# A change to a kernel

A Trainium2 kernel in raw Bass. Each change is traced through the code before it is run; then its result is given, and at the end why.

## The inputs

From the reference program:

~~~python
D_MODEL = 1024
BATCH = 1
SEQ = 1024
DEPTH = 1
CTX_LEN = 256
GRID_W = 64
D_MIX = D_MODEL
D_LRU = D_MIX // 2
LRU_BLOCKS = 8
LRU_BLOCK_W = D_LRU // LRU_BLOCKS
CONV_W = 4
LRU_C = 8.0
GLA_HEADS = 4
D_GLA_V = D_MIX - D_LRU
D_GLA_K = D_GLA_V // 2
GLA_DK = D_GLA_K // GLA_HEADS
GLA_DV = D_GLA_V // GLA_HEADS
GATE_RANK = 16
GATE_TAU = 16.0
GLA_CHUNK = 64
N_EXPERTS = 32
TOP_K = 4
D_EXPERT = D_MODEL
SWIGLU_LIMIT = 7.0
SWIGLU_ALPHA = 1.702
MOE_BLOCK = 128
N_MOD = 6
DEEPNORM_ALPHA = (2.0 * DEPTH) ** 0.25
DEEPNORM_BETA = (8.0 * DEPTH) ** -0.25
LN_EPS = 1e-5
RMS_EPS = 1e-6
SPLIT_SIZES = (D_LRU, D_LRU, D_GLA_K, D_GLA_K, D_GLA_V, D_GLA_V, GATE_RANK)
D_IN = sum(SPLIT_SIZES)
SPLIT_POINTS = tuple(sum(SPLIT_SIZES[:i + 1]) for i in range(len(SPLIT_SIZES) - 1))
kernel_name = "hymba_rglru_gla_moe_dit_layer"
f32 = jnp.float32
~~~

The reference program's inputs, by name, type and shape:

~~~text
x: float32 [1, 1024, 1024]
c: float32 [1, 1024]
ctx: float32 [1, 256, 1024]
c_ctx: float32 [1024]
w_ada: float32 [1, 1024, 6144]
b_ada: float32 [1, 6144]
w_in: float32 [1, 1024, 2576]
conv_w: float32 [1, 4, 512]
conv_b: float32 [1, 512]
lru_wa: float32 [1, 2, 8, 64, 64]
lru_ba: float32 [1, 2, 512]
lru_wx: float32 [1, 2, 8, 64, 64]
lru_bx: float32 [1, 2, 512]
lru_lam: float32 [1, 2, 512]
gla_wa: float32 [1, 2, 16, 256]
gla_ba: float32 [1, 2, 256]
gla_norm_g: float32 [1, 512]
w_out: float32 [1, 1024, 1024]
ln1_g: float32 [1, 1024]
ln1_b: float32 [1, 1024]
w_router: float32 [1, 1024, 32]
b_router: float32 [1, 32]
w_gate: float32 [1, 32, 1024, 1024]
b_gate: float32 [1, 32, 1024]
w_up: float32 [1, 32, 1024, 1024]
b_up: float32 [1, 32, 1024]
w_down: float32 [1, 32, 1024, 1024]
b_down: float32 [1, 32, 1024]
ln2_g: float32 [1, 1024]
ln2_b: float32 [1, 1024]
~~~

## The kernel

This version passes the check below. Parts that the changes do not touch are left out, as marked.

~~~python
import math
from contextlib import ExitStack
import concourse.bass as bass
from concourse import mybir
ALU = mybir.AluOpType
ACT = mybir.ActivationFunctionType
AX_X = mybir.AxisListType.X
F32 = mybir.dt.float32
I32 = mybir.dt.int32
U32 = mybir.dt.uint32
P = 128
BANK = 512
ds = bass.ds
class Chain:
    def __init__(self, eng, sem):
        self.eng, self.sem, self.n = eng, sem, 0
    def link(self, ins):
        self.n += 1
        ins.then_inc(self.sem, 1)
        self.eng.wait_ge(self.sem, self.n)
def layer(nc, x, c, ctx, c_ctx, w_ada, b_ada, w_in, conv_w, conv_b, lru_wa, lru_ba, lru_wx, lru_bx,
          lru_lam, gla_wa, gla_ba, gla_norm_g, w_out, ln1_g, ln1_b, w_router, b_router, w_gate,
          b_gate, w_up, b_up, w_down, b_down, ln2_g, ln2_b, out):
    SEQ, D = x.shape[1], x.shape[2]
    CTX = ctx.shape[1]
    L = SEQ + CTX
    GRID_W = 64
    ROWS = SEQ // GRID_W
    KD = D // P
    NT, NTC = SEQ // P, CTX // P
    D_LRU = conv_w.shape[2]
    JL = D_LRU // P
    DK, DV = 64, 128
    HEADS = (D - D_LRU) // DV
    PAIRS = HEADS // 2
    RANK = gla_wa.shape[2]
    CH = 64
    NCH, NCHC = SEQ // CH, CTX // CH
    NE, TOPK = w_router.shape[2], 4
    ALPHA = 2.0 ** 0.25
    LN_EPS, RMS_EPS = 1e-5, 1e-6
    LIMIT, SWIGLU = 7.0, 1.702
    HT, QR = 64, 32
    QW = D // 4
    MAXJ = NE - 1 + SEQ * TOPK // P
    OUTER, INNER = 16, 4
    assert OUTER * INNER >= MAXJ + 1
    JOBS = OUTER * INNER
    JW = JOBS + 4
    GUP, DNP = 8, 4
    NC = 8
    J_TYP, J_ORD, J_E, J_FIRST, J_LIVE, J_NJ, J_STORED, J_THREE = range(8)
    TROWS = OUTER * INNER + 4
    NOTOKEN = 1 << 20
    segs_all = [(0, 512), (512, 1024), (1024, L)]
    segs_lat = segs_all[:2]
    h2_dram = nc.dram_tensor("h2_rows", [SEQ, D], F32).ap()
    acc_dram = nc.dram_tensor("stream_rows", [SEQ, D], F32).ap()
    tab_dram = nc.dram_tensor("job_table", [P, NC], I32).ap()
    ctxs = ExitStack()
    with ctxs:
        def sb(name, shape, dt=F32):
            return ctxs.enter_context(nc.sbuf_tensor(name, shape, dt))
        def sem(name):
            return ctxs.enter_context(nc.semaphore(name))
# ... lines 66 to 77 left out
        C_C, C_CTX, C_BADA, C_CONVW, C_CONVB = 0, 8, 16, 32, 48
        C_BA, C_BX, C_LAM, C_GBA, C_GN, NPAR = 52, 60, 68, 76, 80, 84
        AW = 45056
        arena = sb("arena", [P, AW])
        def reg(off, *shape):
            n = 1
            for s in shape:
                n *= s
            assert off + n <= AW
            v = arena[:, off:off + n]
            if len(shape) == 2:
                v = v.rearrange("p (a b) -> p a b", a=shape[0])
            if len(shape) == 3:
                v = v.rearrange("p (a b c) -> p a b c", a=shape[0], b=shape[1])
            if len(shape) == 4:
                v = v.rearrange("p (a b c d) -> p a b c d", a=shape[0], b=shape[1], c=shape[2])
            return v
        O_YT, O_XL, O_QT, O_KT, O_V, O_AL, O_U, O_L, O_W, O_Z = (
            0, 8192, 13312, 15360, 17920, 23040, 24320, 34560, 39680, 42752)
        YT = reg(O_YT, KD, SEQ)
        XL = reg(O_XL, JL, L)
        QT = reg(O_QT, PAIRS, SEQ)
        KT = reg(O_KT, PAIRS, L)
        V = reg(O_V, NT + NTC, HEADS * DV)
        AL = reg(O_AL, L)
        wada1 = [reg(off, 2, 4 * BANK) for off in (0, 4096, O_U, O_U + 4096)]
        AS = 2 * P
# ... lines 105 to 111 left out
        WRING = 3
# ... lines 113 to 122 left out
        NSLOT = 2 + NCH
# ... lines 124 to 128 left out
        O_X1 = 24576
# ... lines 130 to 138 left out
        O_RT = o
        o = O_X1 + 18432
        OH = reg(o, NT, TOPK, NE); o += 1024
# ... lines 142 to 184 left out
        CW = D // 4
        tok_g = reg(O_X1 + 18432, 4, JW).bitcast(I32)
        gidx = lw[:, 1808:1812].bitcast(U32)
        slots = masks[:, 0, :].bitcast(F32)
# ... lines 189 to 194 left out
        csil = sb("csil", [P, KD, 2])
        wa_sb = sb("wa_sb", [P, 2, 2 * P])
        decay = sb("decay", [P, 2, 2, NCH + NCHC])
        ssq, rr = par[:, C_BADA:C_BADA + 2 * NT], par[:, C_C:C_C + 2 * NT]
        ring = [reg(2048 * q, 2, D) for q in range(GUP + DNP)]
        o = O_X1 + 8192
        xg = reg(o, D); o += 1024
        xT = reg(o, KD, P); o += 1024
        gb = reg(o, D); o += 1024
        ub = reg(o, D); o += 1024
        sg = reg(o, D); o += 1024
        aT = reg(o, KD, P); o += 1024
        act_rows = reg(O_X1 + 19456, D)
        yb = reg(o, D); o += 1024
        ebias = reg(o, 3, D); o += 3072
        assert o <= AW
        xacc = reg(16384, 2, D)
        brow = adarow[0:1, 0:3, :].rearrange("p a b -> p (a b)")
        mod2 = ada1[:, :, :, :].rearrange("p a b c -> p (a b c)")[:, 0:2 * KD].rearrange("p (s k) -> p s k", s=2)
        fin = reg(0, NT, D)
        ln2r = reg(8192, 2, D)
        lnx = reg(10240, 2, D)
        EARLY = 4
        last_is = reg(O_X1 + 4096, EARLY, P)
        last_tok = lw[:, 620:621]
        psall = ctxs.enter_context(nc.psum_tensor("psall", [P, 8 * BANK], F32))
# ... lines 221 to 223 left out
        FULL = [(0, P, 0, 0, D)]
        HALF = [(HT * j, HT * j + HT, 0, BANK * j, BANK) for j in range(2)]
        QUARTER = [(QR * j, QR * j + QR, BANK, QW * j, QW) for j in range(4)]
        JOB_KINDS = {4: (FULL, 0, D), 3: (HALF + QUARTER, 0, BANK + QW), 2: (HALF, 0, BANK), 1: (QUARTER, BANK, BANK + QW)}
        QUARTER_AT = {1: 0, 3: HT}
# ... lines 229 to 261 left out
        x_scaled, x_stored = sem("x_scaled"), [sem("x_stored0"), sem("x_stored1")]
        iota_ready, top_exp_in, top_exp, tab_stored, tab_ready = (
            sem("iota_ready"), sem("top_exp_in"), sem("top_exp"), sem("tab_stored"), sem("tab_ready"))
        tab_col, moe_clear, mod_turned = sem("tab_col"), sem("moe_clear"), sem("mod_turned")
        y_biased, w_now = sem("y_biased"), sem("w_now")
        d_gu = [sem(f"d_gu{q}") for q in range(GUP)]
        d_dn = [sem(f"d_dn{q}") for q in range(DNP)]
        d_bias, d_bdn, bias_spread, bdn_spread = sem("d_bias"), sem("d_bdn"), sem("bias_spread"), sem("bdn_spread")
        gu_used, dn_used, gu_free = sem("gu_used"), sem("dn_used"), sem("gu_free")
        xg_ready, xT_ready = sem("xg_ready"), sem("xT_ready")
        g_biased, sg_ready, u_clipped, ug_ready, act_ready = (
            sem("g_biased"), sem("sg_ready"), sem("u_clipped"), sem("ug_ready"), sem("act_ready"))
        act_spread, aT_ready = sem("act_spread"), sem("aT_ready")
        y_dve, y_stored, yq_stored, yb_free = sem("y_dve"), sem("y_stored"), sem("yq_stored"), sem("yb_free")
        gidx_ready, sidx_ready = sem("gidx_ready"), sem("sidx_ready")
        d_fin = [sem(f"d_fin{t}") for t in range(NT)]
        d_ln2, ln2_scaled, fin_ready, fin_stored = (
            sem("d_ln2"), sem("ln2_scaled"), sem("fin_ready"), sem("fin_stored"))
        row_mid, row_sq = sem("row_mid"), sem("row_sq")
        JB = 5
        CQ, CK, CV = 2 * D_LRU, 2 * D_LRU + PAIRS * P, 2 * D_LRU + 2 * PAIRS * P
        CG = CV + HEADS * DV
        CA = CG + HEADS * DV
        jobs = []
        tiles = [("conv", j, j * P, P) for j in range(JL)]
# ... lines 287 to 291 left out
        for n, (kind, j, c0, w) in enumerate(tiles):
# ... lines 293 to 301 left out
        NPA, NPV = counts
# ... lines 303 to 317 left out
        last_tile = {n: i for i, (_, _, _, n) in enumerate(jobs) if n is not None}
        def arena_rev(ap, n):
            return ap[:, n - 1::-1]
        def uT_in(n):
            v = ps[4 + n % 4]
            return v[:, :].rearrange("p (r w) -> p r w", w=GRID_W) if n < 16 else v[:, 0:CTX]
        def uT_out(n):
            return colmajor(uT[:, n % 8, 0:SEQ], 8 * (n // 8), 8) if n < 16 else uT[:, n % 8, SEQ:L]
        def grid_half(ap, seg):
            w0, w1 = seg[0] // ROWS, seg[1] // ROWS
            return ap.rearrange("p (r w) -> p w r", w=GRID_W)[:, w0:w1, :]
        def grid_cols(ap, w0, w1):
            return ap.rearrange("p (r w) -> p w r", w=GRID_W)[:, w0:w1, :]
        def half(ap):
            return ap[:, :].rearrange("p (w r) -> p w r", r=ROWS)
        def colmajor(ap, r0, nr):
            return ap.rearrange("p (w r) -> p r w", r=ROWS)[:, r0:r0 + nr, :]
        order = [[NCH + i for i in range(NCHC)] + list(range(NCH)),
                 [NCH + NCHC - 1 - i for i in range(NCHC)] + list(range(NCH))[::-1]]
        def slot(n):
            return n % 2 if n < NCHC else 2 + n - NCHC
        NS = NCHC + NCH
        def settle(eng):
            eng.sem_inc(settled, 1)
        KEY_GROUPS = [(0, [(0, t) for t in range(4)]), (1, [(0, t) for t in range(4, 8)]),
                      (2, [(0, 8), (0, 9), (1, 8), (1, 9)]), (3, [(1, t) for t in range(4)]),
                      (0, [(1, t) for t in range(4, 8)])]
        STATE_GROUPS = [list(range(8)), list(range(8, 16)), list(range(16, NS - 1))]
        def state_at(pr, g, d, n):
            before_ = 2 * sum(len(m) for m in STATE_GROUPS[:g]) + d * len(STATE_GROUPS[g])
            return 2 * pr * (NS - 1) + before_ + STATE_GROUPS[g].index(n) + 1
        def chunked(ap):
            return ap.rearrange("p (a b i) -> p b a i", a=4, b=KD)
        def natural(ap):
            return ap.rearrange("p (b a i) -> p b a i", a=4, b=KD)
        def by_feature(ap):
            return ap.rearrange("p (i b) -> p b i", b=KD)
        def by_block(ap):
            return ap.rearrange("p (b i) -> p b i", b=KD)
        def o_at(T, h):
            return ps[4 + 2 * h + T // 4][:, (T % 4) * P:(T % 4 + 1) * P]
        def total(T):
            return psall[:, 2 * T * BANK:(2 * T + 2) * BANK] if T < EARLY else fin[:, T]
        block = ctxs.enter_context(nc.Block())
        @block.sync
        def _(sp):
            def rows(src, n):
                return src.rearrange("(a b) -> a b", b=P) if n else src
            at = [0]
            def param(ap, n):
                sp.dma_start(prow[at[0]:at[0] + n, :], ap).then_inc(d_par, 16)
                at[0] += n
            param(c[0].rearrange("(a b) -> a b", b=P), 8)
# ... lines 371 to 386 left out
            def proj_tile(n):
                _, _, c0, w = tiles[n]
                if n >= WRING:
                    sp.wait_ge(proj_done, last_tile[n - WRING] + 1)
                sp.dma_start(wring[n % WRING][:, :, 0:w], win_v[:, :, c0:c0 + w]).then_inc(d_win[n % WRING], 16)
            def ada_piece(i):
                if i:
                    sp.wait_ge(ada_summed, i)
                c0 = 2 * D + i * AS
                sp.dma_start(wada2, wada_v[:, :, c0:c0 + AS]).then_inc(d_adaw, 16)
# ... lines 397 to 429 left out
            def gu_pieces(e, u):
                for q in range(GUP):
                    if u is not None:
                        sp.wait_ge(gu_used, GUP * u + (q + 1))
                    w_v = (w_gate, w_up)[q % 2][0].rearrange("e (q c p) n -> e q p c n", c=2, p=P)[:, q // 2]
                    sp.dma_start(ring[q], w_v[ds(e, 1)].rearrange("a p c n -> p (a c) n")).then_inc(d_gu[q], 16)
# ... lines 436 to 455 left out
            def dn_pieces(e, u):
                for q in range(DNP):
                    sp.wait_ge(dn_used, DNP * u + (q + 1))
                    w_v = w_down[0].rearrange("e (p k) n -> e p k n", k=KD)[:, :, 2 * q:2 * q + 2]
                    sp.dma_start(ring[GUP + q], w_v[ds(e, 1)].rearrange("a p c n -> p (a c) n")).then_inc(d_dn[q], 16)
            def bias_rows(e):
                for g, b_v in enumerate((b_gate, b_up)):
                    sp.dma_start(brow[:, g * D:(g + 1) * D], b_v[0][ds(e, 1)]).then_inc(d_bias, 16)
            def down_row(e):
                sp.dma_start(brow[:, 2 * D:3 * D], b_down[0][ds(e, 1)]).then_inc(d_bdn, 16)
# ... lines 466 to 469 left out
            with sp.Fori(0, OUTER) as o4:
                live = sp.value_load(tab[0:1, ds(o4 * (INNER * NC) + J_LIVE, 1)], min_val=0, max_val=1)
                with sp.If(live > 0):
                    with sp.Fori(0, INNER) as i4:
                        u = o4 * INNER + i4
                        nxt = sp.value_load(tab[0:1, ds(u * NC + (2 * NC + J_FIRST), 1)], min_val=0, max_val=1)
                        with sp.If(nxt > 0):
                            e = sp.value_load(tab[0:1, ds(u * NC + (2 * NC + J_E), 1)], min_val=0, max_val=NE - 1)
                            spread = sp.value_load(tab[0:1, ds(u * NC + (NC + J_ORD), 1)], min_val=16, max_val=16 * NE)
                            sp.wait_ge(bias_spread, spread)
                            settle(sp)
                            bias_rows(e)
                            gu_pieces(e, u)
                        now = sp.value_load(tab[0:1, ds(u * NC + (NC + J_FIRST), 1)], min_val=0, max_val=1)
                        with sp.If(now > 0):
                            ed = sp.value_load(tab[0:1, ds(u * NC + (NC + J_E), 1)], min_val=0, max_val=NE - 1)
                            with sp.If(u > 0):
                                spread = sp.value_load(tab[0:1, ds(u * NC + J_ORD, 1)], min_val=16, max_val=16 * NE)
                                sp.wait_ge(bdn_spread, spread)
                                settle(sp)
                            down_row(ed)
# ... lines 491 to 540 left out
        def down(pe, kind, u, order_):
            pe.wait_ge(aT_ready, u + 1)
            pe.wait_ge(y_biased, u + 1)
            sweeps = {4: ("full",), 3: ("half", "quarter"), 2: ("half",), 1: ("quarter",)}[kind]
            for sweep in sweeps:
                for k in range(KD):
# ... lines 547 to 564 left out
                    if k % 2 and sweep == sweeps[-1]:
                        mm.then_inc(dn_used, 1)
        def by_kind(eng, t, what):
            with eng.If(t > 2):
                with eng.If(t > 3):
                    what(4)
                with eng.Else():
                    what(3)
                eng.nop()
            with eng.Else():
                with eng.If(t == 2):
                    what(2)
                with eng.If(t == 1):
                    what(1)
                eng.nop()
        def job_row(eng, regs, row):
            eng.reg_load(regs, tab[0:1, ds(row * NC, len(regs))])
        def typ_of(eng, reg):
            return eng.snap(reg, min_val=0, max_val=4)
        def ord_of(eng, reg, bounded):
            eng.reg_alu(bounded, reg, 16, ALU.max)
            return eng.snap(bounded, min_val=16, max_val=16 * NE)
        @block.tensor
        def _(pe):
# ... lines 589 to 599 left out
            def turn_ada():
                pe.wait_ge(arow1_ready, 4)
                for q in range(2 * KD):
                    j, m = q // 4, q % 4
                    r = slice(32 * j, 32 * j + 2)
                    mm = pe.transpose(ps[j][:, 2 * m:2 * m + 2], arow1[r, m * P:(m + 1) * P], ident[r, r])
                mm.then_inc(arow1_out, 1)
# ... lines 607 to 633 left out
            for what, i in plan:
# ... lines 635 to 647 left out
                if what == "ada":
# ... lines 649 to 652 left out
                    pe.wait_ge(ada_summed, i)
                    pe.wait_ge(lru_sig, min(3 * i + 3, 12 * JL))
                    pe.matmul(ps[7][:, CTX:CTX + AS], ones[:, :], ada_sum, start=True, stop=True).then_inc(ada2_mm, 1)
                if what == "z":
# ... lines 657 to 683 left out
            def turn_keys(pr):
                pe.wait_ge(qk_decayed, 4 * pr + 4)
                for g, (bank, group) in enumerate(KEY_GROUPS):
                    if g == 4:
                        pe.wait_ge(ke_ready, 5 * pr + 1)
                    for c, (d, t) in enumerate(group):
                        mm = pe.transpose(ps[bank][:, c * P:(c + 1) * P], gLA[:, d, t * P:(t + 1) * P], ident[:, :])
                    mm.then_inc(ke_turned, 1)
# ... lines 692 to 704 left out
            def scores(pr, T):
                if T >= 2:
                    pe.wait_ge(sc_ready, 2 * (NT * pr + T - 1))
                for d in range(2):
                    for h in range(2):
                        mm = pe.matmul(ps[2 * (T % 2) + h][:, d * P:(d + 1) * P],
                                       gK[pr][64 * h:64 * h + 64, d, T * P:(T + 1) * P],
                                       gQ[pr][64 * h:64 * h + 64, d, T * P:(T + 1) * P], start=True, stop=True)
                mm.then_inc(sc_mm, 1)
# ... lines 714 to 729 left out
            def mix(pr):
                pe.wait_ge(s_ready, 2 * (pr + 1) * (NS - 1))
                scores(pr, 0)
                for T in range(NT):
                    if T + 1 < NT:
                        scores(pr, T + 1)
                    outputs(pr, T)
            def turn_outputs(pr):
                for T in range(NT):
                    pe.wait_ge(on_act, NT * pr + 4 * (T // 4) + 4)
                    if pr:
                        pe.wait_ge(on_dve, 4 * (T // 4) + 4)
                    for h in range(2):
                        mm = pe.transpose(o_at(T, h), gN[:, T, h, :], ident[:, :])
                    mm.then_inc(on_turned, 1)
# ... lines 745 to 762 left out
            def ranks(T):
                pe.wait_ge(sel_ready, T + 1)
                if T:
                    pe.matmul(ps[7][:, T * NE:(T + 1) * NE], ones[:, :], Mc[:, T - 1, :], start=True, stop=False,
                              skip_group_check=True)
                pe.matmul(ps[7][:, T * NE:(T + 1) * NE], tri[:, :], Mx[:, T, :], start=(T == 0), stop=True,
                          skip_group_check=True).then_inc(rank_mm, 1)
            def out_lru(t):
                if t >= 2:
                    pe.wait_ge(y_gated, 2 * (t - 1))
                for s in range(2):
                    for k in range(JL):
                        pe.matmul(ps[2 * (t % 2) + s][:, :], YT[:, k, t * P:(t + 1) * P],
                                  wout[:, k, s * BANK:(s + 1) * BANK], start=(k == 0), stop=False)
            def out_gla(t):
                for s in range(2):
                    for k in range(JL, KD):
                        mm = pe.matmul(ps[2 * (t % 2) + s][:, :], YT[:, k, t * P:(t + 1) * P],
                                       wout[:, k, s * BANK:(s + 1) * BANK], start=False, stop=(k == KD - 1))
                    mm.then_inc(out_mm, 1)
            def turn_rows(T):
                pe.wait_ge(x1_ready, T + 1)
                if T >= 1:
                    pe.wait_ge(h2T_ready, 2 * T)
                for k in range(KD):
                    mm = pe.transpose(ps[4 + k // 4][:, (k % 4) * P:(k % 4 + 1) * P],
                                      X1[:, T, k * P:(k + 1) * P], ident[:, :])
                    if k % 4 == 3:
                        mm.then_inc(h2_turned, 1)
            def first_rows(T):
                pe.wait_ge(list_in, T + 1)
                pe.matmul(ps[0][:, 0:TOPK], first_is[:, T, :], id1[:, T, :], start=(T == 0), stop=(T == NT - 1),
                          skip_group_check=True).then_inc(list_mm, 1)
            def logits(T):
                if T == 0:
                    pe.wait_ge(d_rt, 32)
                pe.wait_ge(h2T_ready, 2 * T + 2)
                if T >= 1:
                    pe.wait_ge(sel_ready, T)
                for k in range(KD):
                    mm = pe.matmul(ps[6][:, 0:NE], h2T[:, k, :], wrt[:, k, :],
                                   start=(k == 0), stop=(k == KD - 1))
                mm.then_inc(logit_mm, 1)
                if T >= 1:
                    ranks(T - 1)
# ... lines 808 to 860 left out
            pe.wait_ge(tab_ready, 16)
            typ_p, ord_p, typ_c, ord_c, typ_n, ord_n, wait_p, wait_c = (
                pe.alloc_register(f"pe_{n}") for n in ("typ_p", "ord_p", "typ_c", "ord_c", "typ_n", "ord_n", "wait_p", "wait_c"))
            job_row(pe, [typ_p, ord_p], 1)
            job_row(pe, [typ_c, ord_c], 2)
            t0, o0 = typ_of(pe, typ_p), ord_of(pe, ord_p, wait_p)
            by_kind(pe, t0, lambda kind: gate_up(pe, kind, 0, o0, 0, KD // 2))
            job_lists()
            by_kind(pe, t0, lambda kind: gate_up(pe, kind, 0, o0, KD // 2, KD))
            with pe.Fori(0, OUTER) as o4:
                with pe.If(typ_of(pe, typ_p) + typ_of(pe, typ_c) > 0):
                    with pe.Fori(0, INNER) as i4:
                        u = o4 * INNER + i4 + 1
                        with pe.If(typ_of(pe, typ_p) + typ_of(pe, typ_c) > 0):
                            t, on_ = typ_of(pe, typ_c), ord_of(pe, ord_c, wait_c)
                            by_kind(pe, t, lambda kind: gate_up(pe, kind, u, on_, 0, KD))
                            tp, op_ = typ_of(pe, typ_p), ord_of(pe, ord_p, wait_p)
                            job_row(pe, [typ_n, ord_n], u + 2)
                            by_kind(pe, tp, lambda kind: down(pe, kind, u, op_))
# ... lines 880 to 883 left out
            def sum_rows(T, w, rows, first):
                for h in range(2):
                    mm = pe.matmul(ps[2 * T + h], w, rows[:, h * BANK:(h + 1) * BANK], start=first, stop=not first)
                return mm
# ... lines 888 to 897 left out
        def _(act):
# ... lines 899 to 904 left out
            for j in (0, 2):
                act.copy(arow1[32 * j:32 * j + 2, :], ps[1][32 * j:32 * j + 2, :]).then_inc(arow1_ready, 1)
            act.wait_ge(ada1_ready, 1)
            for n in range(0, 24, 2):
# ... lines 909 to 913 left out
            def logit_size(pr, d):
                n = 3 * (2 * pr + d)
                if pr:
                    act.wait_ge(qk_decayed, 4 * pr)
                gbias = par[:, C_GBA + d * PAIRS + pr:C_GBA + d * PAIRS + pr + 1]
                for b, (s0, s1) in enumerate(segs_all):
                    act.wait_ge(z_min, n + b + 1)
                    act.activation(gBC[d][:, s0:s1], ps[JB + b][:, 0:s1 - s0], ACT.Abs, bias=gbias).then_inc(z_abs, 1)
            def log_term(pr, d):
                n = 2 * pr + d
                act.wait_ge(z_abs, 3 * n + 3)
                act.activation(gBC[d], gBC[d], ACT.Exp, scale=-1.0).then_inc(z_log, 1)
                act.wait_ge(z_log, 2 * n + 1)
                act.activation(gBC[d], gBC[d], ACT.Ln, bias=1.0).then_inc(z_log, 1)
            def decays(pr, d):
                n = 2 * pr + d
                act.wait_ge(cum_step, 8 if pr else 2 * n + 2)
                act.activation(gQ[pr][:, d], gBC[d][:, 0:SEQ], ACT.Exp, scale=1.0 / 16).then_inc(eq_act, 1)
                act.activation(gK[pr][:, d], gBC[d][:, 0:SEQ], ACT.Exp, scale=-1.0 / 16).then_inc(eq_act, 1)
                act.wait_ge(ends_in, 2 * n + 2)
                act.activation(gLA[:, d], gLA[:, d], ACT.Exp, scale=1.0 / 16).then_inc(ends_exp, 1)
                act.activation(decay[:, pr, d], decay[:, pr, d], ACT.Exp, scale=1.0 / 16).then_inc(ends_exp, 1)
            act.wait_ge(cl_ready, 2)
            for what, i in plan:
# ... lines 938 to 971 left out
                else:
# ... lines 973 to 982 left out
                    elif by_act[i]:
                        act.wait_ge(proj_done, i + 1)
                        if kind == "v":
                            act.copy(V[:, j, :], src[:, :]).then_inc(proj_act, 1)
                        elif kind == "gate":
                            ng = 2 * j + seg[0] // BANK
# ... lines 989 to 994 left out
            def keys_out(pr):
                for g, (bank, group) in enumerate(KEY_GROUPS):
                    act.wait_ge(ke_turned, 5 * pr + g + 1)
                    if pr and g == 0:
                        act.wait_ge(s_ready, 2 * (NS - 1))
                    for d in sorted({d for d, _ in group}):
                        c = [i for i, (e, _) in enumerate(group) if e == d]
                        t = [group[i][1] for i in c]
                        mm = act.copy(gKT[:, d, t[0]:t[-1] + 1, :],
                                      ps[bank][:, c[0] * P:(c[-1] + 1) * P].rearrange("p (a b) -> p a b", b=P))
                    mm.then_inc(ke_ready, 1)
            def squares(pr, T):
                act.wait_ge(o_mm, NT * pr + 4 * (T // 4) + 4)
                if pr and T == 0:
                    act.wait_ge(rms_root, 1)
                    act.wait_ge(on_turned, NT)
                for h in range(2):
                    mm = act.activation(gN[:, T, h, :], o_at(T, h),
                                        ACT.Square, accum_out=ssq[:, 2 * T + h:2 * T + h + 1])
                mm.then_inc(ssq_ready, 1)
            def root(pr):
                act.wait_ge(ssq_ready, NT * (pr + 1))
                if pr:
                    act.wait_ge(rr_ready, pr)
                act.activation(ssq[:, :], ssq[:, :], ACT.Sqrt, scale=1.0 / DV, bias=eps_rms[:, :]).then_inc(rms_root, 1)
            def scaled(pr, T, h):
                return act.activation(gN[:, T, h, :], o_at(T, h),
                                      ACT.Copy, scale=rr[:, 2 * T + h:2 * T + h + 1])
# ... lines 1023 to 1044 left out
            def std(n):
                act.wait_ge(var_ready, n + 1)
                act.activation(small[:, 48:49], small[:, 13:14], ACT.Sqrt, bias=eps_ln[:, :]).then_inc(std_ready, 1)
            act.wait_ge(mod_turned, 1)
            act.copy(mod2, ps[6][:, 2 * NE:2 * NE + 4 * KD].rearrange("p (s k a) -> p s k a", s=2, a=2)[:, :, :, 0]).then_inc(ada1_ready, 1)
            std(0)
            for T in range(NT):
# ... lines 1052 to 1057 left out
                for b in range(2 if T + 1 < NT else 1):
                    act.wait_ge(h2_turned, 2 * T + b + 1)
                    if b == 0 and T:
                        act.wait_ge(logit_mm, T)
                    for k in range(4 * b, 4 * b + 4):
                        mm = act.activation(h2T[:, k, :], ps[4 + b][:, (k % 4) * P:(k % 4 + 1) * P], ACT.Identity,
                                            bias=mod2[:, 0, k:k + 1], scale=mod2[:, 1, k:k + 1])
                    mm.then_inc(h2T_ready, 1)
                if T + 1 < NT:
                    std(T + 1)
            act.wait_ge(top_exp_in, 1)
            act.activation(ev, ev, ACT.Exp).then_inc(top_exp, 1)
            def spread(u, kind):
                act.wait_ge(act_ready, u + 1)
                if kind == 1:
                    act.nop().then_inc(act_spread, 1)
                    return
                if kind == 4:
                    moves = [(t, a, QW * a) for t in range(4) for a in range(4)]
                else:
                    moves = [(t, 2 * j + h, QW * h) for t in range(2) for j in range(2) for h in range(2)]
                for t, a, c in moves:
                    of = QR * t + (0 if kind == 4 else HT * (a // 2))
                    mm = act.copy(by_block(act_rows[QR * a:QR * a + QR, QW * t:QW * t + QW]),
                                  by_feature(ub[of:of + QR, c:c + QW]))
                mm.then_inc(act_spread, 1)
            act.wait_ge(tab_ready, 16)
            typ_p, typ_c = (act.alloc_register(f"act_{n}") for n in ("typ_p", "typ_c"))
            act.reg_mov(typ_p, 0)
            job_row(act, [typ_c], 1)
            with act.Fori(0, OUTER) as o4:
                with act.If(typ_of(act, typ_p) + typ_of(act, typ_c) > 0):
                    with act.Fori(0, INNER) as i4:
                        u = o4 * INNER + i4
                        with act.If(typ_of(act, typ_p) > 0):
                            by_kind(act, typ_of(act, typ_p), lambda kind: spread(u, kind))
                            act.nop()
                        with act.If(typ_of(act, typ_c) > 0):
                            act.wait_ge(g_biased, u + 1)
                            act.activation(sg, gb, ACT.Sigmoid, scale=SWIGLU).then_inc(sg_ready, 1)
                        act.reg_mov(typ_p, typ_c)
                        job_row(act, [typ_c], u + 2)
                    act.nop()
            def row_total(T):
                if T < EARLY:
                    act.wait_ge(half_mm, 3 + T)
                else:
                    act.wait_ge(d_fin[T], 16)
                act.activation(lnx[:, 0], total(T), ACT.Copy, accum_out=ln_sum[:, T:T + 1]).then_inc(row_mid, 1)
            def row_mean(T):
                act.wait_ge(row_mid, 2 * T - 1)
                act.activation(ln_neg[:, T:T + 1], ln_sum[:, T:T + 1], ACT.Copy, scale=-1.0 / D).then_inc(row_mid, 1)
            def row_squares(T):
                act.wait_ge(row_mid, 2 * T)
                act.activation(lnx[:, 1], total(T), ACT.Square, bias=ln_neg[:, T:T + 1],
                               accum_out=ln_sq[:, T:T + 1]).then_inc(row_sq, 1)
            def row_std(T):
                act.wait_ge(row_sq, T)
                act.activation(ln_std[:, T:T + 1], ln_sq[:, T:T + 1], ACT.Sqrt, scale=1.0 / D, bias=eps_ln[:, :]).then_inc(std_ready, 1)
# ... lines 1117 to 1128 left out
        def _(dve):
# ... lines 1130 to 1169 left out
            def logit_min(pr, d):
                n = 3 * (2 * pr + d)
                gbias = par[:, C_GBA + d * PAIRS + pr:C_GBA + d * PAIRS + pr + 1]
                for b, (s0, s1) in enumerate(segs_all):
                    dve.wait_ge(z_mm, n + b + 1)
                    dve.tensor_scalar(gZ[pr][:, d, s0:s1], ps[JB + b][:, 0:s1 - s0], gbias, 0.0, ALU.add, ALU.min).then_inc(z_min, 1)
            def cumulate(pr, d):
                n = 2 * pr + d
# ... lines 1178 to 1195 left out
            def decayed(pr, d):
                n = 2 * pr + d
                dve.wait_ge(eq_act, 2 * n + 1)
                dve.tensor_tensor(gQ[pr][:, d], gQ[pr][:, d], QT[:, pr], ALU.mult)
                dve.wait_ge(eq_act, 2 * n + 2)
                dve.tensor_tensor(gK[pr][:, d], gK[pr][:, d], KT[:, pr, 0:SEQ], ALU.mult).then_inc(qk_decayed, 1)
                dve.wait_ge(ends_exp, 2 * n + 1)
                dve.tensor_tensor(gLA[:, d], gLA[:, d], KT[:, pr], ALU.mult).then_inc(qk_decayed, 1)
# ... lines 1204 to 1319 left out
            def causal(pr, T):
                dve.wait_ge(sc_mm, NT * pr + T + 1)
                if T >= 2 or pr:
                    dve.wait_ge(o_mm, NT * pr + T - 1)
                if T < 2 and not pr:
                    dve.wait_ge(gla_const, 2)
                for h in range(2):
                    dve.copy_predicated(gSc[:, T % 2, h], masks[:, :, :],
                                        ps[2 * (T % 2) + h][:, 0:2 * P].rearrange("p (d b) -> p d b", d=2)).then_inc(sc_ready, 1)
            def invert(pr):
                dve.wait_ge(rms_root, pr + 1)
                if pr:
                    dve.wait_ge(on_act, NT)
                dve.reciprocal(rr[:, :], ssq[:, :]).then_inc(rr_ready, 1)
            def gate_outputs(pr):
                for T in range(NT):
                    dve.wait_ge(on_turned, NT * pr + 4 * (T // 4) + 4)
                    for h in range(2):
                        H = 2 * pr + h
                        yv = YT[:, JL + H].rearrange("p (r w) -> p w r", w=GRID_W)[:, 8 * T:8 * T + 8, :]
                        ov = o_at(T, h).rearrange("p (w r) -> p w r", r=ROWS)
                        dve.scalar_tensor_tensor(out=yv, in0=ov, scalar=par[:, C_GN + H:C_GN + H + 1], in1=yv, op0=ALU.mult,
                                                 op1=ALU.mult).then_inc(gla_done, 1)
# ... lines 1343 to 1371 left out
            def stats(v):
                for s in range(2):
                    link(dve.bn_stats(st[:, 6 * s:6 * s + 6], v[:, s * BANK:(s + 1) * BANK]))
                link(dve.bn_aggr(mv, st))
                dve.nop().then_inc(var_ready, 1)
                nstat[0] += 1
                dve.wait_ge(std_ready, nstat[0])
                link(dve.reciprocal(small[:, 49:50], small[:, 48:49]))
# ... lines 1380 to 1397 left out
            def first_ranks(T, done):
                dve.wait_ge(rank_mm, done)
                link(dve.tensor_copy(rank0[:, T:T + 1], ps[7][:, T * NE:T * NE + 1]))
            def first_slots(T):
                dve.tensor_scalar(first_is[:, T, :], slots, rank0[:, T:T + 1], Mx[:, T, 0:1], ALU.is_equal,
                                  ALU.mult).then_inc(list_in, 1)
# ... lines 1404 to 1444 left out
            def weigh(u, kind, order_):
                parts, lo, hi = JOB_KINDS[kind]
                dve.wait_ge(y_dve, u + 1)
                if kind > 1:
# ... lines 1449 to 1454 left out
                dve.wait_ge(yb_free, u + 1)
                for p0, p1, c, b, n in parts:
                    mm = dve.tensor_tensor(yb[p0:p1, c:c + n], psY[p0:p1, c:c + n], ebias[p0:p1, 2, b:b + n], ALU.add)
                mm.then_inc(y_biased, 1)
                dve.wait_ge(w_now, u + 1)
                dve.wait_ge(y_biased, u + 2)
                for p0, p1, c, b, n in parts:
                    mm = dve.scalar_tensor_tensor(out=yb[p0:p1, c:c + n], in0=yb[p0:p1, c:c + n],
                                                  scalar=(wcolq if c else wcol)[p0:p1],
                                                  in1=adarow[p0:p1, 3, b:b + n], op0=ALU.mult, op1=ALU.mult)
                mm.then_inc(y_dve, 1)
            def turn_rows_in():
                dve.transpose(xT.rearrange("p b (t s) -> p t b s", t=4), xg.rearrange("p (t b i) -> p t b i", t=4, b=KD)).then_inc(xT_ready, 1)
            def swiglu(u, kind):
                parts, lo, hi = JOB_KINDS[kind]
                s7 = 1.0 / (1.0 + math.exp(-SWIGLU * LIMIT))
                dve.wait_ge(gu_used, u * GUP + GUP)
                dve.wait_ge(bias_spread, order_)
                for p0, p1, c, b, n in parts:
                    mm = dve.tensor_tensor(gb[p0:p1, c:c + n], psG[p0:p1, c:c + n], ebias[p0:p1, 0, b:b + n], ALU.add)
                mm.then_inc(g_biased, 1)
                for p0, p1, c, b, n in parts:
                    mm = dve.scalar_tensor_tensor(out=ub[p0:p1, c:c + n], in0=psU[p0:p1, c:c + n], scalar=1.0,
                                                  in1=ebias[p0:p1, 1, b:b + n], op0=ALU.add, op1=ALU.add)
                mm.then_inc(gu_free, 1)
                w = slice(lo, hi)
                dve.wait_ge(gu_free, u + 2)
                dve.tensor_scalar(ub[:, w], ub[:, w], 1.0 - LIMIT, 1.0 + LIMIT, ALU.max, ALU.min).then_inc(u_clipped, 1)
                dve.wait_ge(g_biased, u + 1)
                dve.wait_ge(u_clipped, u + 1)
                dve.scalar_tensor_tensor(out=ub[:, w], in0=gb[:, w], scalar=LIMIT, in1=ub[:, w], op0=ALU.min,
                                         op1=ALU.mult).then_inc(ug_ready, 1)
                dve.wait_ge(sg_ready, u + 1)
                dve.wait_ge(ug_ready, u + 1)
                for p0, p1, c, b, n in parts:
                    if p0 == 0:
                        w = slice(c, c + n)
                        out, in0, in1 = ub[:, w], sg[:, w], ub[:, w]
                        if c:
                            out, in0, in1 = by_block(act_rows[:, w]), by_feature(in0), by_feature(in1)
                        mm = dve.scalar_tensor_tensor(out=out, in0=in0, scalar=s7, in1=in1, op0=ALU.min, op1=ALU.mult)
                mm.then_inc(act_ready, 1)
            def turn_act(kind):
                lo, hi = JOB_KINDS[kind][1] // QW, JOB_KINDS[kind][2] // QW
                dve.transpose(aT.rearrange("p b (t s) -> p t b s", t=4)[:, lo:hi],
                              act_rows.rearrange("p (t b i) -> p t b i", t=4, b=KD)[:, lo:hi]).then_inc(aT_ready, 1)
            first_ranks(NT - 1, NT + 1)
            first_slots(NT - 1)
            CNT, NQ, NJ, IJ, JS, NN, IO, ON, T0, T1, PAD, N3, I3 = range(13)
            r = lambda i: rt[:, i]
            ri = lambda i: rt[:, i].bitcast(I32)
            link(dve.tensor_copy(r(CNT), ps[7][:, NT * NE:(NT + 1) * NE]))
            link(dve.memset(r(ON), 1.0))
            def cumulative(dst, src):
                link(dve.tensor_tensor_scan(r(dst), r(ON), r(src), 0.0, ALU.mult, ALU.add))
            dve.wait_ge(list_mm, NT)
            dve.tensor_tensor(first4, ps[0][:, 0:TOPK], quarter_of, ALU.mult).then_inc(list_ready, 1)
            link(dve.tensor_scalar(r(CNT)[:, 0:1], r(CNT)[:, 0:1], 1.0, None, ALU.max))
            link(dve.tensor_scalar(ri(T0), r(CNT), float(QR - 1), None, ALU.add))
            link(dve.tensor_scalar(ri(T1), ri(T0), 5, None, ALU.logical_shift_right))
            link(dve.tensor_copy(r(NQ), ri(T1)))
# ... lines 1516 to 1523 left out
            link(dve.tensor_tensor(r(JS), r(IJ), r(NJ), ALU.subtract))
            link(dve.tensor_scalar(r(NN), r(NQ), 1.0, None, ALU.min))
            cumulative(IO, NN)
            link(dve.tensor_scalar(r(N3), r(PAD), 1.0, None, ALU.is_equal))
            cumulative(I3, N3)
            U = small[:, 16:32]
# ... lines 1530 to 1556 left out
            turn_rows_in()
            dve.nop().then_inc(aT_ready, 1)
            dve.nop().then_inc(act_ready, 1)
            dve.nop().then_inc(y_dve, 2)
            dve.nop().then_inc(y_biased, 2)
# ... lines 1562 to 1600 left out
            for a in range(4):
                q = slice(QR * a, QR * a + QR)
                mm = dve.tensor_scalar(tok_g[q, :, 1:1 + JOBS], chunk_ids[q], 4.0, float(a - 4), ALU.mult, ALU.add)
            link(mm)
# ... lines 1605 to 1614 left out
            for h in range(2):
                q = slice(HT * h, HT * h + HT)
                link(dve.tensor_scalar(ids[q, 1], ids[q, 1], 2.0, float(h), ALU.mult, ALU.add))
            for h in range(4):
                q = slice(QR * h, QR * h + QR)
                link(dve.tensor_scalar(ids[q, 2:4], ids[q, 2:4], 4.0, float(h), ALU.mult, ALU.add))
            link(dve.tensor_tensor(tok_f[:, :, 1:1 + JOBS], ids, gone, ALU.add))
            dve.nop().then_inc(moe_clear, 1)
            dve.wait_ge(tab_ready, 16)
            typ_p, ord_p, typ_c, ord_c, typ_n, ord_n, wait_p, wait_c = (
                dve.alloc_register(f"dve_{n}") for n in ("typ_p", "ord_p", "typ_c", "ord_c", "typ_n", "ord_n", "wait_p", "wait_c"))
            rows_in, rows_n, wait_n = (dve.alloc_register(f"dve_{n}") for n in ("rows_in", "rows_n", "wait_n"))
            dve.reg_mov(typ_p, 0)
            dve.reg_mov(ord_p, 16)
            dve.reg_mov(rows_in, 64)
            job_row(dve, [typ_c, ord_c], 1)
            with dve.Fori(0, OUTER) as o4:
                with dve.If(typ_of(dve, typ_p) + typ_of(dve, typ_c) > 0):
                    with dve.Fori(0, INNER) as i4:
                        u = o4 * INNER + i4
                        tp = typ_of(dve, typ_p)
                        with dve.If(tp > 0):
                            dve.wait_ge(act_spread, u)
                            settle(dve)
                            by_kind(dve, tp, turn_act)
                        job_row(dve, [typ_n, ord_n], u + 2)
                        with dve.If(typ_of(dve, typ_n) > 0):
                            dve.reg_alu(rows_n, typ_n, 16, ALU.mult)
                            dve.reg_alu(rows_in, rows_in, rows_n, ALU.add)
                            dve.reg_alu(wait_n, rows_in, 64, ALU.max)
                            rows_due = dve.snap(wait_n, min_val=64, max_val=64 * JOBS)
                            dve.wait_ge(xg_ready, rows_due)
                            settle(dve)
                            dve.wait_ge(gu_used, u * GUP + GUP)
                            settle(dve)
                            turn_rows_in()
                        order_ = ord_of(dve, ord_c, wait_c)
                        by_kind(dve, typ_of(dve, typ_c), lambda kind: swiglu(u, kind))
                        with dve.If(tp > 0):
                            orderp = ord_of(dve, ord_p, wait_p)
                            with dve.If(typ_of(dve, typ_c) < 1):
                                link(dve.tensor_copy(last_tok, tok_f[:, 0, ds(u, 1)]))
                                for T in range(EARLY):
                                    link(dve.tensor_scalar(last_is[:, T, :], slots, float(P * T), last_tok, ALU.add, ALU.is_equal))
                            by_kind(dve, tp, lambda kind: weigh(u, kind, orderp))
                            dve.nop()
                        for to, of in ((typ_p, typ_c), (ord_p, ord_c), (typ_c, typ_n), (ord_c, ord_n)):
                            dve.reg_mov(to, of)
                    dve.nop()
            dve.wait_ge(d_ln2, 32)
# ... lines 1665 to 1680 left out
        def _(pool):
# ... lines 1682 to 1723 left out
            def gather(col, n, kind):
                pool.tensor_copy(gidx.bitcast(I32).unsqueeze(2), tok_g[:, :, col]).then_inc(gidx_ready, 1)
                pool.wait_ge(gidx_ready, n)
                settle(pool)
                rows_in(kind)
            def rows_in(kind):
                for t in range(kind):
                    pool.indirect_dma_start(out=xg[:, CW * t:CW * (t + 1)], out_offset=None,
                                            in_=h2_dram.rearrange("a (j n) -> (a j) n", n=CW),
                                            in_offset=bass.IndirectOffsetOnAxis(ap=gidx[:, t:t + 1], axis=0)).then_inc(xg_ready, 16)
            def scatter(u, kind):
                if kind > 1:
# ... lines 1736 to 1741 left out
                def add_rows(index, cols, n):
                    to = acc_dram.rearrange("a (j n) -> (a j) n", j=n) if n > 1 else acc_dram
                    return pool.indirect_dma_start(out=to, out_offset=bass.IndirectOffsetOnAxis(ap=index, axis=0),
                                                   in_=yb[:, cols], in_offset=None, bounds_check=n * SEQ - 1,
                                                   oob_is_err=False, compute_op=ALU.add)
                if kind == 4:
                    add_rows(sidx, slice(0, D), 1).then_inc(y_stored, 16)
                if kind == 3:
                    done = pool.value_load(tab[0:1, ds(u * NC + J_THREE, 1)], min_val=16, max_val=16 * NE)
                    add_rows(sidxq, slice(BANK, BANK + QW), 4).then_inc(yq_stored, 16)
                    pool.wait_ge(yq_stored, done)
                    settle(pool)
                if kind in (2, 3):
                    add_rows(sidx, slice(0, BANK), 2).then_inc(y_stored, 16)
                if kind == 1:
                    add_rows(sidxq, slice(BANK, BANK + QW), 4).then_inc(y_stored, 16)
            pool.wait_ge(moe_clear, 1)
            rows_in(4)
# ... lines 1760 to 1769 left out
            def spread_rows():
                pool.partition_broadcast(ebias[:, 0:2].rearrange("p a n -> p (a n)"), brow[:, 0:2 * D]).then_inc(bias_spread, 16)
            def spread_down():
                pool.partition_broadcast(ebias[:, 2], brow[:, 2 * D:3 * D]).then_inc(bdn_spread, 16)
# ... lines 1774 to 1822 left out
_INS = ['x', 'c', 'ctx', 'c_ctx', 'w_ada', 'b_ada', 'w_in', 'conv_w', 'conv_b', 'lru_wa', 'lru_ba', 'lru_wx', 'lru_bx',
        'lru_lam', 'gla_wa', 'gla_ba', 'gla_norm_g', 'w_out', 'ln1_g', 'ln1_b', 'w_router', 'b_router', 'w_gate',
        'b_gate', 'w_up', 'b_up', 'w_down', 'b_down', 'ln2_g', 'ln2_b']
def kernel(**inputs):
# ... lines 1827 to 1832 left out
    for name in _INS:
        a = _np.ascontiguousarray(inputs[name])
        arrays[f"in_{name}_dram"] = a
        args.append(nc.dram_tensor(f"in_{name}_dram", a.shape, _mybir.dt.from_np(a.dtype), kind="ExternalInput").ap())
    args.append(nc.dram_tensor("out_dram", inputs["x"].shape, _mybir.dt.float32, kind="ExternalOutput").ap())
# ... lines 1838 to 1841 left out
~~~

## The check

Each version is built for the chip and then run in the instruction-level simulator with its race detector on. The run must end, and the outputs must be finite and agree with the reference within bounds. A version can fail by a data race, a semaphore race, a deadlock, NaN or inf, wrong values, a read of memory that it has not written, or a refusal by the build. The simulator fills memory that was never written with NaN and refuses most reads of bytes that still belong to an earlier tile. The race detector takes semaphore waits and drains, with what follows from them, as order. Queue order serves between TensorE's matmuls and transposes, except in the row-tile case below; on another engine it does not order a compute instruction's write after an earlier compute instruction's read, whatever the distance. It also counts as data races, when nothing orders them, two engines on one PSUM bank and 32-partition quadrant, reads included; two matmuls from different row tiles of one tiling mode into one bank and quadrant; and two Pool instructions in which different Q7 cores both read or both write the same 16 partitions, the cores being counted from each operand's start partition. A wait on an engine's compute instruction covers its earlier compute instructions. Most reads of SBUF or PSUM bytes last written under another tensor's name are refused, padding included.

## Change 1, to the kernel above

~~~diff
--- before.py
+++ after.py
@@ -204,7 +204,6 @@
         ub = reg(o, D); o += 1024
         sg = reg(o, D); o += 1024
         aT = reg(o, KD, P); o += 1024
-        act_rows = reg(O_X1 + 19456, D)
         yb = reg(o, D); o += 1024
         ebias = reg(o, 3, D); o += 3072
         assert o <= AW
@@ -271,7 +270,7 @@
         xg_ready, xT_ready = sem("xg_ready"), sem("xT_ready")
         g_biased, sg_ready, u_clipped, ug_ready, act_ready = (
             sem("g_biased"), sem("sg_ready"), sem("u_clipped"), sem("ug_ready"), sem("act_ready"))
-        act_spread, aT_ready = sem("act_spread"), sem("aT_ready")
+        aT_ready = sem("aT_ready")
         y_dve, y_stored, yq_stored, yb_free = sem("y_dve"), sem("y_stored"), sem("yq_stored"), sem("yb_free")
         gidx_ready, sidx_ready = sem("gidx_ready"), sem("sidx_ready")
         d_fin = [sem(f"d_fin{t}") for t in range(NT)]
@@ -352,8 +351,6 @@
             return ap.rearrange("p (b a i) -> p b a i", a=4, b=KD)
         def by_feature(ap):
             return ap.rearrange("p (i b) -> p b i", b=KD)
-        def by_block(ap):
-            return ap.rearrange("p (b i) -> p b i", b=KD)
         def o_at(T, h):
             return ps[4 + 2 * h + T // 4][:, (T % 4) * P:(T % 4 + 1) * P]
         def total(T):
@@ -1067,20 +1064,6 @@
                     std(T + 1)
             act.wait_ge(top_exp_in, 1)
             act.activation(ev, ev, ACT.Exp).then_inc(top_exp, 1)
-            def spread(u, kind):
-                act.wait_ge(act_ready, u + 1)
-                if kind == 1:
-                    act.nop().then_inc(act_spread, 1)
-                    return
-                if kind == 4:
-                    moves = [(t, a, QW * a) for t in range(4) for a in range(4)]
-                else:
-                    moves = [(t, 2 * j + h, QW * h) for t in range(2) for j in range(2) for h in range(2)]
-                for t, a, c in moves:
-                    of = QR * t + (0 if kind == 4 else HT * (a // 2))
-                    mm = act.copy(by_block(act_rows[QR * a:QR * a + QR, QW * t:QW * t + QW]),
-                                  by_feature(ub[of:of + QR, c:c + QW]))
-                mm.then_inc(act_spread, 1)
             act.wait_ge(tab_ready, 16)
             typ_p, typ_c = (act.alloc_register(f"act_{n}") for n in ("typ_p", "typ_c"))
             act.reg_mov(typ_p, 0)
@@ -1089,9 +1072,6 @@
                 with act.If(typ_of(act, typ_p) + typ_of(act, typ_c) > 0):
                     with act.Fori(0, INNER) as i4:
                         u = o4 * INNER + i4
-                        with act.If(typ_of(act, typ_p) > 0):
-                            by_kind(act, typ_of(act, typ_p), lambda kind: spread(u, kind))
-                            act.nop()
                         with act.If(typ_of(act, typ_c) > 0):
                             act.wait_ge(g_biased, u + 1)
                             act.activation(sg, gb, ACT.Sigmoid, scale=SWIGLU).then_inc(sg_ready, 1)
@@ -1486,18 +1466,24 @@
                                          op1=ALU.mult).then_inc(ug_ready, 1)
                 dve.wait_ge(sg_ready, u + 1)
                 dve.wait_ge(ug_ready, u + 1)
-                for p0, p1, c, b, n in parts:
-                    if p0 == 0:
-                        w = slice(c, c + n)
-                        out, in0, in1 = ub[:, w], sg[:, w], ub[:, w]
-                        if c:
-                            out, in0, in1 = by_block(act_rows[:, w]), by_feature(in0), by_feature(in1)
-                        mm = dve.scalar_tensor_tensor(out=out, in0=in0, scalar=s7, in1=in1, op0=ALU.min, op1=ALU.mult)
-                mm.then_inc(act_ready, 1)
+                dve.scalar_tensor_tensor(out=ub[:, w], in0=sg[:, w], scalar=s7, in1=ub[:, w], op0=ALU.min,
+                                         op1=ALU.mult).then_inc(act_ready, 1)
+            def turn_part(p0, p1, q0, t, c):
+                return dve.transpose(aT[q0:q0 + p1 - p0, :, QR * t:QR * t + QR],
+                                     by_feature(ub[p0:p1, c:c + QW]))
             def turn_act(kind):
-                lo, hi = JOB_KINDS[kind][1] // QW, JOB_KINDS[kind][2] // QW
-                dve.transpose(aT.rearrange("p b (t s) -> p t b s", t=4)[:, lo:hi],
-                              act_rows.rearrange("p (t b i) -> p t b i", t=4, b=KD)[:, lo:hi]).then_inc(aT_ready, 1)
+                if kind == 4:
+                    for t in range(4):
+                        for a in range(4):
+                            mm = turn_part(QR * t, QR * t + QR, QR * a, t, QW * a)
+                if kind in (2, 3):
+                    for t in range(2):
+                        for a in range(4):
+                            of = HT * (a // 2) + QR * t
+                            mm = turn_part(of, of + QR, QR * a, t, QW * (a % 2))
+                if kind in (1, 3):
+                    mm = turn_part(0, P, 0, 2, BANK)
+                mm.then_inc(aT_ready, 1)
             first_ranks(NT - 1, NT + 1)
             first_slots(NT - 1)
             CNT, NQ, NJ, IJ, JS, NN, IO, ON, T0, T1, PAD, N3, I3 = range(13)
@@ -1634,7 +1620,7 @@
                         u = o4 * INNER + i4
                         tp = typ_of(dve, typ_p)
                         with dve.If(tp > 0):
-                            dve.wait_ge(act_spread, u)
+                            dve.wait_ge(act_ready, u + 1)
                             settle(dve)
                             by_kind(dve, tp, turn_act)
                         job_row(dve, [typ_n, ord_n], u + 2)
~~~

### Trace

1. The hunks, in order.
- `act_rows` (arena, `O_X1 + 19456`) is deleted. The `act_spread` semaphore and `by_block` are deleted.
- ACT loses `spread` and its call in the job loop, so it no longer waits on `act_ready`, copies `ub` to `act_rows`, or increments `act_spread`.
- `swiglu`'s last product now always writes `ub[:, w]`.
- `turn_part` is new. `turn_act` issues 1, 8, 9 or 16 DVE transposes from `ub` into `aT`, with `aT_ready` on the last.
- The DVE loop waits for `act_ready >= u + 1` in place of `act_spread >= u`.

2. Are the index maps the same as before? With `KD = 8` and `QW = 256`, `by_feature(ub[p0:p1, c:c+QW])` has shape [32, 8, 32], and `aT[q0:q0+32, :, 32t:32t+32]` has shape [32, 8, 32].
- Kind 4: the old move put rows 32t, columns 256a, into `act_rows` quadrant a, block t. The new one reads `ub[32t:32t+32, 256a:]` and writes `aT` quadrant a, columns 32t. They are equal.
- Kind 2: for t = 1, a = 3 the old source is `of = 32 + 64 = 96`, column 256. The new one is `HT * (3 // 2) + 32 = 96`, column `QW * 1 = 256`. They are equal.
- Kind 1: the old code transposed `act_rows[:, 512:768]`, so lo = 2, hi = 3. The new one reads `ub[:, 512:768]` and writes block t = 2. They are equal.
- Kind 3 is the union of the last two, t = 0, 1, 2, as before.
The values agree.

3. Is the new final product complete? `w = slice(lo, hi)` was set above it: (0, 1024), (0, 768), (0, 512), (512, 768). In the old loop the parts with `p0 == 0` covered the same columns on all 128 partitions. For kind 1 the columns 512 to 768 of `ub` were written by the four QUARTER parts, and `sg` is written whole by `act.activation(sg, gb, ACT.Sigmoid, ...)`. Nothing unwritten is newly read.

4. Operand legality. Each transpose has one fp32 SBUF input and an SBUF output, with start partitions 0, 32, 64 or 96. Input step 8 along i replaces a contiguous run, and the output step is as in the old call. The Trainium skill describes the DVE transpose as 32x32 blocks; for a block written to another quadrant than it was read from it states no ban. With a single tensor input, the two-input quadrant hang does not arise. This leaves a small doubt about the build, not a finding.

5. Counts for `act_ready`. `dve.nop().then_inc(act_ready, 1)` gives 1 before the loop. `swiglu(0)` in trip 0 gives 2, and `swiglu(u)` gives u + 2. In trip 1 the DVE waits for 2, in trip 5 for 6, in the trip after the last job n - 1 for n + 1. Each is already due from an earlier instruction of the same queue, so there is no hang. The wait also makes the `ub` product complete before the transposes read it, which queue order alone would not do.

6. Counts for `aT_ready`. It starts at 1, and trip u adds one, giving u + 1. PE's `down(pe, kind, u, ...)` waits for `aT_ready >= u + 1`. It is incremented once, on the last transpose of every kind, and completion of the last covers the earlier ones. `aT`'s reuse after the older `down` reads rests on waits in `weigh` and `down`, partly left out; the diff does not move them.

7. ACT's removed waits. The sigmoid of trip u overwrites `sg`, which the product of `swiglu(u - 1)` read. ACT still has `act.wait_ge(g_biased, u + 1)`, and that increment is on a DVE instruction later than the product, so the earlier read is covered.

8. Removed order on `ub`. Who reads `ub` last before the next write? Formerly ACT's `spread`; the DVE's wait on `act_spread` ordered its later `ub` writes after those copies. Now the readers are the transposes in `turn_act`. The next write is in `swiglu(u)` of the same trip: `mm = dve.scalar_tensor_tensor(out=ub[p0:p1, c:c + n], in0=psU[...]...)`. This is a DVE write after a DVE read, and queue order does not count for that. Some wait between them must depend on the transposes.

9. The waits in between, for trip 1 (job 0 turned, job 1 computed).
- `dve.wait_ge(xg_ready, rows_due)`: the rows of job 2, from Pool's gathers. A gather that waited for this trip's `aT_ready` through PE's `down` and `weigh` would wait for `weigh`, which the DVE issues after this very wait, so that chain cannot exist.
- `dve.wait_ge(gu_used, u * GUP + GUP)` with u = 1: 16, reached when PE finishes `gate_up` for job 1. In PE's loop with its u = 1, `gate_up(pe, kind, u, on_, 0, KD)` is issued before `down(pe, kind, u, op_)`, and it is `down` that waits for `aT_ready >= 2`. So `gu_used` = 16 does not imply the transposes are done. `gate_up`'s body is partly left out; nothing printed makes it wait on `aT_ready`.
- `dve.wait_ge(bias_spread, order_)`: bias rows broadcast by Pool for job 1's expert, requested by SP a trip ahead or before the loop. No printed link to `aT_ready`.
- `settle` increments `settled` from the sequencer and waits for nothing. `job_row` and the register operations wait for no datapath instruction either.
- The write of `gb` increments `g_biased`, but the DVE first waits for `g_biased` after the `ub` writes.

10. Could the intervening `turn_rows_in` or the `gb` additions serve by distance? They are DVE instructions on the same queue, and the stated check gives them no ordering role, whatever the distance. `dve.wait_ge(gu_free, u + 2)` comes after the first `ub` writes, too late for them.

11. A contrast in the old text: `act_rows` was also read by a DVE transpose and later written by the DVE for kinds 1 and 3. That write followed `dve.wait_ge(sg_ready, u + 1)`, and ACT's sigmoid followed `g_biased`, an increment later than the transpose. That order was real, but it stands after the `ub` overwrite.

12. Reach. Two consecutive jobs with overlapping `ub` columns suffice: job u - 1 full reads columns 0 to 1024, and job u of any kind writes some of them. Many jobs occur over 4096 token assignments, and trip 1 already shows the pair if job 1's `ub` columns overlap job 0's.

13. Weighing. Values, counts and shapes hold. The cross-quadrant transpose carries a little build risk, met earlier if real, but no printed rule supports it. The unordered pair of a transpose reading `ub` and the `scalar_tensor_tensor` overwriting `ub` follows from the printed waits on every schedule. The forecast is a data race on `ub` in the job loop.

Verdict before the run: it fails with a data race (chance of passing: 13 in 100).

### Result

The version failed with a data race.

~~~text
RaceCondition: Single-core race (core 0)
WRITE(arena) without proper synchronization with prior op READ(arena) which is DVE instruction #760, but this WRITE is only synchronized with DVE instructions through #759.
Prior Instruction I-5615 : DVE StreamTranspose out=[dt.float32@arena_set+37888:[[45056, 32], [128, 8], [1, 32]]] in=[dt.float32@arena_set+35840:[[45056, 32], [1, 8], [8, 32]]] 
Current Instruction I-5714 : DVE TensorScalarPtr out=[dt.float32@arena_set+35840:[[45056, 128], [1, 1024]]] in=[dt.float32@psall_set+1024:[[4096, 128], [1, 1024]], 1, dt.float32@arena_set+40960:[[45056, 128], [1, 1024]]] op0=AluOpType.add reverse0=False op1=AluOpType.add reverse1=False apply_transpose=False is_tensor_scalar_addr=False is_scalar_tensor_tensor=True is_tensor_tensor_scan=False negate_second_output=False  update:S[gu_free]++1
~~~

## Trying a fix

Steps 8 and 9 found it. Arena column 35840 is `ub`; instruction #760 is `turn_act`'s first transpose, its output at 37888 being `aT`, and I-5714 is the `gu_free` addition. A wait for the transposes must precede that write; `aT_ready` already counts them.

~~~diff
--- before.py
+++ after.py
@@ -1454,4 +1454,5 @@
                     mm = dve.tensor_tensor(gb[p0:p1, c:c + n], psG[p0:p1, c:c + n], ebias[p0:p1, 0, b:b + n], ALU.add)
                 mm.then_inc(g_biased, 1)
+                dve.wait_ge(aT_ready, u + 1)
                 for p0, p1, c, b, n in parts:
                     mm = dve.scalar_tensor_tensor(out=ub[p0:p1, c:c + n], in0=psU[p0:p1, c:c + n], scalar=1.0,
~~~

`aT_ready` is 1 before trip 0 and u + 1 after trip u's last transpose, so the wait needs only increments queued earlier and cannot deadlock. It covers all 1, 8, 9 or 16 transposes before any `ub` overwrite, and the next increment follows it in queue order. The build already accepted the cross-quadrant transposes. What remains is a wrong block mapping in them, or a hidden order once supplied by `act_spread` at a left-out line; neither looks likely. Chance of passing: 87 in 100.

The patched version passed the check.

It was not run on a chip. For the check, the pass also settles the two risks that the forecast named: the block mapping, and an order that `act_spread` might have given a left-out line. The patch cures the fault and keeps the whole change. It gives up only the freedom of the first `ub` write, and of what the DVE queue holds behind it, to start before the transposes complete. The wait could also stand earlier, before the `gb` additions.

## Why change 1 failed

The check takes no order from the DVE queue for a write after an earlier read, so a wait has to supply it. In the original kernel ACT's `spread` read `ub`, and `dve.wait_ge(act_spread, u)` ordered those copies before the overwrite. The new wait on `act_ready` orders only the product before the transposes.

On a chip (not run) the reported read looks safe. By the Trainium skill's VectorE page, a model of held instructions, the next transpose writes another quadrant and starts only when all earlier Vector instructions have finished.

The trace in hindsight. The forecast was right. Steps 8 and 9 decided it, and both hold. Step 4's doubt about transposes into another quadrant is closed for the check: the failing version was built and ran, and the patched version keeps them and passed. Step 9 leaned on left-out lines for `gate_up` and Pool's gathers, step 6 on those of `weigh` and `down`; the message bears out step 9, and the pass showed no fault at the lines that step 6 relied on.

To carry over. When a change moves the reading of a buffer from another engine to the engine that next overwrites it, look for a wait or a drain, direct or through a chain of waits, that puts the read's completion before that overwrite: the check takes no order from the DVE queue for a write after a read.
